# A change to a kernel

A Trainium2 kernel in raw Bass. Each change is traced through the code before it is run; then its result is given, and at the end why.

## The inputs

From the reference program:

~~~python
D_MODEL = 1024
BATCH = 1
SEQ = 256
DEPTH = 2
N_A_LAYERS = DEPTH // 2
N_B_LAYERS = DEPTH - N_A_LAYERS
A_CHUNK = 128
A_GROUPS = 8
A_WIDTH = 2 * D_MODEL
A_GROUP_DIM = A_WIDTH // A_GROUPS
B_HEADS = 16
B_HEAD_DIM = D_MODEL // B_HEADS
B_BLOCK = 256
B_TOPK = 3
B_QCHUNK = 32
N_EXPERTS = 64
TOP_K = 8
N_GROUPS = 8
TOPK_GROUPS = 4
EXPERT_DIM = 256
SHARED_DIM = 256
ROUTED_SCALE = 2.5
MOE_ROW_BLOCK = 128
RMS_EPS = 1e-6
LN_EPS = 1e-5
NEG_INF = -1e30
POOL_GROUPS = 4
POOL_GROUP_DIM = 128
POOL_WIDTH = POOL_GROUPS * POOL_GROUP_DIM
POOL_WINDOWS = (2, 4, 8, 16)
LRU_HEADS = 10
LRU_HEAD_DIM = 128
LRU_WIDTH = LRU_HEADS * LRU_HEAD_DIM
CONV_WIDTH = 4
LRU_C = 8.0
D_FF = 2816
EPS = 1e-6
IN_WIDTH = POOL_WIDTH + 2 * LRU_WIDTH + 2 * D_MODEL
_drawn_inputs = setup_inputs
def setup_inputs(seed=0):
    out = dict(first_inputs(seed))
    for name, value in second_inputs(seed + 1).items():
        if name != "x":
            out[name + "_2"] = value
    return out
def setup_inputs(seed=0):
    import zlib
    import numpy as np
    out = dict(_drawn_inputs(seed))
    spreads = {}
    factors = {'norm_mix': 8.0,
     'norm_ffn': 2.809,
     'a_b_in': 8.0,
     'a_ln_g': 8.0,
     'a_ln_b': 8.0,
     'a_b_s': 8.0,
     'kv_norm': 8.0,
     'kv_ada_b': 8.0,
     'norm_ffn1_2': 4.689,
     'norm_mix_2': 3.841,
     'pool_b_2': 54.765,
     'conv_b_2': 3.251,
     'lru_b_a_2': 48.228,
     'lru_b_x_2': 24.067,
     'norm_ffn2_2': 5.632,
     'final_norm_2': 8.777}
    for name, (base, spread) in spreads.items():
        noise = np.random.default_rng([zlib.crc32(name.encode()), seed]).standard_normal(out[name].shape)
        drawn = base * np.exp(spread * noise) if base else spread * noise
        out[name] = __import__('jax').numpy.asarray(drawn.astype(out[name].dtype))
    for name, factor in factors.items():
        out[name] = (out[name] * factor).astype(out[name].dtype)
    return out
~~~

## The kernel

This version passes the check below. Parts that the changes do not touch are left out, as marked.

~~~python
import math
from contextlib import ExitStack
import concourse.bass as bass
from concourse import mybir
F32 = mybir.dt.float32
F32R = mybir.dt.float32r
U32 = mybir.dt.uint32
ALU = mybir.AluOpType
ACT = mybir.ActivationFunctionType
AX = mybir.AxisListType
P = 128
D = 1024
K = D // P
S = 256
TT = S // P
W = 256
# ... lines 17 to 27 left out
OVER = 32
# ... lines 29 to 31 left out
FF_UNITS = 2816 // W
POOL_UNITS = 512 // W
LRU_UNITS = 1280 // W
# ... lines 35 to 47 left out
GM_UNITS = 24
# ... lines 49 to 52 left out
HALF = 512
RMS_EPS = 1e-6
LN_EPS = 1e-5
NEG = -1e30
GONE = -3e38
# ... lines 58 to 63 stand in the diff
    over = [("over", j) for j in range(OVER)]
    kinds = ["BB"] * 2 + ["BO", "BO", "BB"] * 14 + ["BO"] * 4
    pairs = [tuple((base if c == "B" else over).pop(0) for c in kind) for kind in kinds]
    assert not base and not over
# ... lines 68 to 88 left out
class Books:
    def __init__(self):
        self.n = {}
        self.at = {}
    def book(self, what, key, count=1):
        self.at[what, key] = self.n.get(what, 0)
        self.n[what] = self.at[what, key] + count
    def own(self, bk, key, count=1):
        self.book(bk, key, count)
        self.book("own" + bk, key, count)
    def pair(self, key, count, own=True):
        book = self.own if own else self.book
# ... lines 101 to 103 left out
        for bk in "GUBM":
            self.own(bk, "norm_" + NORMS[n])
    def row(self, key):
        for bk in "MB":
            self.own(bk, "row_" + key)
    def swiglu(self, key, groups):
        self.book("unit", key, 3 * groups)
        self.book("down", key, groups)
        self.book("G", key, groups)
        self.book("U", key, groups)
def pair_bank(f):
    return "GU"[f % 2]
def gate_bank(hd):
    return "UG"[hd % 2]
def book_all():
# ... lines 119 to 131 left out
    for m in range(2):
        b.norm(1 + 2 * m)
        key = f"moe{m}"
# ... lines 135 to 137 left out
        for f, bk in enumerate("UGB"):
# ... lines 139 to 148 left out
        if m == 0:
# ... lines 150 to 152 left out
            b.book("down", "at", 4)
            b.pair("qkv", 12, own=False)
            for bk, count in (("G", PAIRS), ("U", PAIRS), ("B", PAIRS // 2), ("M", PAIRS // 2)):
                b.own(bk, "heads", count)
            b.row("at")
# ... lines 158 to 164 stand in the diff
        b.pair(f"in_{l}", IN_FIRST, own=False)
        for bk in "MB":
            b.own(bk, f"pool_{l}")
        b.pair(f"gates_{l}", LH)
        for f in range(IN_FIRST, IN_UNITS):
# ... lines 170 to 176 stand in the diff
        for bk in "GUBM":
            b.book("own" + bk, f"turned_{l}")
# ... lines 179 to 185 stand in the diff
    for n in range(1, groups):
        order += [("gate", n), ("up", n), ("down", n - 1)]
    return order + [("down", groups - 1)]
# ... lines 189 to 195 left out
def build(nc, A, out):
    b = book_all()
    with ExitStack() as ctx:
# ... lines 199 to 203 left out
        def over(name, home, at, shape, dt=F32):
            return nc.alloc_sbuf_tensor_at(name, shape, dt, offset=place[home] + 4 * at)
        def sem(name):
            return ctx.enter_context(nc.semaphore(name))
# ... lines 208 to 210 left out
        h_hi = sb("h_hi", [P, K, S], F32R)
        h_lo = sb("h_lo", [P, K, S], F32R)
# ... lines 213 to 216 left out
        arena = sb("arena", [P, 16448])
        ident = sb("ident", [P, P])
        ones = sb("ones", [P, P])
        mask = sb("mask", [P, KEYS])
        diag = sb("diag", [P, TT, P])
# ... lines 222 to 228 left out
        before = sb("before", [P, P])
# ... lines 230 to 242 left out
        gains = sb("gains", [P, 11, K])
# ... lines 244 to 254 left out
        stat = sb("stat", [P, 64])
        nmax = sb("nmax", [P, 2, 16])
        late_col = sb("late_col", [P, K])
        eps = sb("eps", [P, 2])
        bank = {
            "Y": ctx.enter_context(nc.psum_tensor("Y", [P, TT, D], F32)),
            "G": ctx.enter_context(nc.psum_tensor("G", [P, 2, S], F32)),
            "U": ctx.enter_context(nc.psum_tensor("U", [P, 2, S], F32)),
            "B": ctx.enter_context(nc.psum_tensor("B", [P, 2, S], F32)),
            "M": ctx.enter_context(nc.psum_tensor("M", [P, 2, S], F32)),
        }
        Y = bank["Y"]
# ... lines 267 to 306 left out
        score_halves = area(1024, S)
        fold = area(16384, E)
# ... lines 309 to 314 stand in the diff
        assert place["part_hi"] == place["ring"] + 4 * RING * UNIT
        assert place["part_lo"] == place["part_hi"] + 4 * SPLIT * UNIT
        wide = over("wide", "ring", 0, [P, RING + 2 * SPLIT, UNIT])
# ... lines 318 to 350 left out
        otok = area(0, TT, D)
        gain_diag = area(0, D)
        gain_row = area(0, D)
        gm_diag = area(8192, D)
        scaled_y = h[:].rearrange("p k s -> p (k s)").rearrange("p (t d) -> p t d", t=TT)
# ... lines 356 to 361 stand in the diff
            return [(a, end) for end, a in sorted(ends)]
        def base_wide(m):
# ... lines 364 to 388 left out
        half_done = sem("half_done")
        gain_ready = sem("gain_ready")
        final_in = sem("final_in")
        filled = {n: sem("filled" + n) for n in "YGUBM"}
        drained = {n: sem("drained" + n) for n in "YGUBM"}
# ... lines 394 to 403 left out
        cact_ready = sem("cact_ready")
        x_ready = sem("x_ready")
# ... lines 406 to 411 stand in the diff
        pick_ready = sem("pick_ready")
        row_list = sem("row_list")
# ... lines 414 to 451 left out
        def arrival(n, turn=0):
            at = order.index(("unit", n)) if n < GM_UNITS else n + FIRST
            return at % RING, turn * (16 * PER_TURN // RING) + 16 * (at // RING + 1)
        def wait_done(eng, n, turn=0):
            eng.wait_ge(unit_done, turn * PER_TURN + (n + 1))
        def wait_full(eng, bk, key, i=0):
            eng.wait_ge(filled[bk], i + (b.at["own" + bk, key] + 1))
        def wait_pair_full(eng, key, f):
            wait_full(eng, pair_bank(f), key, f // 2)
        def wait_drained(eng, bk, key, i=0):
            eng.wait_ge(drained[bk], i + (b.at[bk, key] + 1))
        def wait_pair_drained(eng, key, f):
            wait_drained(eng, pair_bank(f), key, f // 2)
        def wait_free(eng, bk, key, i=0):
            n = i + b.at[bk, key]
            if not (isinstance(n, int) and n == 0):
                eng.wait_ge(drained[bk], n)
# ... lines 469 to 471 left out
        gm = [(ws, A["a_w_s"][0].rearrange("g t s -> t g s")),
              (bs, A["a_b_s"][0]),
              (bias_u[:], A["a_b_in"][0].rearrange("(a n p c) -> a p n c", a=2, p=P, c=2)[0])]
# ... lines 475 to 485 left out
        for at, name in ((2, "norm_ffn"), (5, "norm_ffn1_2"), (7, "norm_mix_2"), (9, "norm_ffn2_2")):
# ... lines 487 to 555 left out
            def swiglu(groups, gate, up, down, gate0=None, up0=None, down0=None):
                part = {"gate": (gate, K), "up": (up, K), "down": (down, 2)}
                first = {"gate": gate0 or gate, "up": up0 or up, "down": down0 or down}
                turns = (groups - 2) // GROUPS_PER_TURN
                seq = swiglu_order(groups)
                for p, n in seq[:5]:
                    load((first[p] if n == 0 else part[p][0])(n), part[p][1])
                at = state[0]
                with eng.Fori(0, turns) as i:
                    for j, (p, n) in enumerate(seq[5:5 + PER_TURN]):
                        load(part[p][0](i * GROUPS_PER_TURN + n), part[p][1], at + j, i)
                state[0] = at + turns * PER_TURN
                for p, n in seq[5 + turns * PER_TURN:]:
                    load(part[p][0](n), part[p][1])
# ... lines 570 to 658 left out
        def _(eng):
# ... lines 660 to 695 left out
            for m in range(LAYERS):
                def load_over(j, to, src, landing):
                    index = bass.IndirectOffsetOnAxis(ap=over_row[:, m, j:j + 1], axis=0)
# ... lines 699 to 712 left out
                for j in range(OVER):
                    if j + 1 < OVER:
                        load_over_wide(j + 1)
# ... lines 716 to 722 stand in the diff
                    rounded[0] += 1
                    if n >= b.n["unit"]:
                        continue
                    slot, landing = arrival(n, turn)
                    eng.wait_ge(landed[slot], landing)
# ... lines 728 to 745 stand in the diff
                for q, bk in enumerate("GUBM"):
                    wait_full(eng, bk, "norm_" + NORMS[n])
                    for dst, gain, shift in outs:
                        for c in range(2):
                            k = 2 * q + c
                            o = eng.activation(dst[:, k, :], bank[bk][:, c, :], ACT.Identity, scale=gain[:, k:k + 1],
                                               bias=shift[:, k:k + 1] if shift is not None else 0.0)
                    o.then_inc(drained[bk], 1)
            def vec(v):
                return ada[:, v * K:(v + 1) * K]
            def experts(m):
                key = f"moe{m}"
                coef_m, shift = coef[:, 1 + 2 * m], vec(3 + 6 * m)
                def gather_out(nb, f, bk="M"):
                    wait_full(eng, bk, f"{key}g{nb}_{f}")
                    for c in range(2):
                        k = 2 * f + c
                        o = eng.activation(gathered[nb % 2][:, k, :], bank[bk][:, c, :], ACT.Identity,
                                           scale=coef_m[:, k:k + 1], bias=shift[:, k:k + 1])
                    o.then_inc(drained[bk], 1)
# ... lines 766 to 797 left out
            def swiglu(key, groups):
                turns = (groups - 2) // GROUPS_PER_TURN
                silu_group(key, 0)
                silu_group(key, 1)
                with eng.Fori(0, turns) as i:
                    for g in range(GROUPS_PER_TURN):
                        silu_group(key, 2 + g, i)
                rounded[0] += (turns - 1) * PER_TURN
                for n in range(2 + turns * GROUPS_PER_TURN, groups):
                    silu_group(key, n)
# ... lines 808 to 855 left out
            for m in range(2):
# ... lines 857 to 872 left out
                if m == 0:
# ... lines 874 to 889 left out
                    def exponents(pair):
                        eng.wait_ge(nmax_ready, pair + 1)
                        q = pair % 2
                        for head in range(2):
                            for t in range(TT):
                                i = 2 * t + head
                                o = eng.activation(prob[:, q, head, spans[t]], smx[:, q, head, spans[t]], ACT.Exp,
                                                   bias=nmax[:, q, 4 + i:5 + i], accum_out=nmax[:, q, 8 + i:9 + i])
# ... lines 898 to 910 left out
                    def turned(pair):
                        for head, bk in enumerate("GU"):
                            wait_full(eng, bk, "heads", pair)
                            eng.activation(pt[:, pair % 2, head, :], bank[bk][:].rearrange("p a s -> p (a s)")[:, 0:KEYS],
                                           ACT.Copy).then_inc(drained[bk], 1)
                    def heads_out(pair):
                        bk = "BM"[pair % 2]
                        wait_full(eng, bk, "heads", pair // 2)
                        eng.activation(ot[:, pair, :], bank[bk][:, 0, :], ACT.Copy).then_inc(drained[bk], 1)
# ... lines 920 to 927 left out
                    heads_out(PAIRS - 2)
                    heads_out(PAIRS - 1)
# ... lines 930 to 944 stand in the diff
                    bk = pair_bank(f)
                    wait_done(eng, unit + f)
                    if f < 2:
                        eng.activation(pl0[:, 2 * f:2 * f + 2, PADP:], bank[bk][:], ACT.Copy).then_inc(drained[bk], 1)
                    elif f < 7:
                        g = 2 * (f - 2)
                        eng.activation(u_lru[:, g:g + 2, PADC:], bank[bk][:], ACT.Copy).then_inc(drained[bk], 1)
                    else:
                        g = 2 * (f - 7)
                        eng.activation(gl[:, g:g + 2, :], bank[bk][:], ACT.Gelu_apprx_tanh).then_inc(drained[bk], 1)
# ... lines 955 to 957 left out
                for hd in range(LH):
# ... lines 959 to 962 left out
                    eng.activation(ia[:, hd, :], bank[bk][:, 1, :], ACT.Sigmoid, bias=bx[:, l, hd:hd + 1])\
                       .then_inc(drained[bk], 1)
# ... lines 965 to 979 left out
                for j, bk in enumerate("GUBM"):
                    eng.activation(quarter(gpool, j), spread(j), ACT.Sigmoid).then_inc(drained[bk], 1)
                for q in range(4):
                    wait_done(eng, unit + IN_UNITS + 4 + q)
                    next_hi()
                    if q == 1:
                        eng.wait_ge(square_ready, l + 1)
                        eng.activation(tl, tl, ACT.Sqrt).then_inc(root_ready, 1)
                for j in range(4):
# ... lines 989 to 998 stand in the diff
        @block.tensor
        def _(eng):
            mm = eng.matmul
            def wait_unit(n, turn=0):
                eng.wait_ge(lo_ready, turn * PER_TURN + (n + 1))
                return part_hi[:, n % SPLIT, :], part_lo[:, n % SPLIT, :]
            def exact(out, w, x, start, stop, **more):
                mm(out, lhsT=w[0], rhs=x[0], start=start, stop=False, **more)
                mm(out, lhsT=w[0], rhs=x[1], start=False, stop=False, **more)
                return mm(out, lhsT=w[1], rhs=x[0], start=False, stop=stop, **more)
            def up_matmuls(parts, bk, stride2, ready=None, h_parts=(h_hi, h_lo), between=None):
                hi, lo = h_parts
                u = [view_a(p) for p in parts]
# ... lines 1012 to 1018 stand in the diff
                    if c == 0 and between is not None:
                        between()
                last.then_inc(unit_done, 1)
            def rows_matmuls(parts, bk, bias=None, ready=None, h_parts=(h_hi, h_lo)):
                hi, lo = h_parts
                u = [view_a(p) for p in parts]
                for t in range(TT):
                    ts = slice(t * P, (t + 1) * P)
                    if bias is not None:
                        row, bias_parts = bias
                        for i, v in enumerate(bias_parts):
                            mm(bank[bk][:, t, :], lhsT=row, rhs=v[:], start=(i == 0), stop=False)
                    for k in range(K):
                        if ready is not None and t == 0:
                            eng.wait_ge(h_ready, ready + k // 2 + 1)
# ... lines 1034 to 1036 left out
            def down_matmuls(parts, rows, first, end, to=None, halves=False):
                u = [view_b(p) for p in parts]
                for t in range(TT):
                    ts = slice(t * P, (t + 1) * P)
                    for half in range(2):
                        hs = slice(half * HALF, (half + 1) * HALF)
                        o = Y[:, t, hs] if to is None else to(2 * t + half)
# ... lines 1044 to 1050 stand in the diff
                eng.wait_ge(rows_ready, turn * GROUPS_PER_TURN + (n + 1))
                return lambda c: (rows_hi[:, n % 2, c, :], rows_lo[:, n % 2, c, :])
            def h_rows(q):
                return lambda c: (h_hi[:, 2 * q + c, :], h_lo[:, 2 * q + c, :])
            def norm_turn(n):
                i = TURNED.index(n)
                for t in range(TT):
                    eng.wait_ge(diag_ready, TT * i + t + 1)
                    for k in range(K):
                        bk = "GUBM"[k // 2]
                        if t == 0 and k % 2 == 0:
                            wait_free(eng, bk, "norm_" + NORMS[n])
                        o = mm(bank[bk][:, k % 2, t * P:(t + 1) * P], lhsT=x[:, t, k::K], rhs=diag[:, t, :], start=True,
# ... lines 1064 to 1069 stand in the diff
                    for q, bk in enumerate("GU"):
                        parts = wait_unit(unit0 + max(3 * n - 1, 0) + q, turn)
                        wait_free(eng, bk, key, turn * GROUPS_PER_TURN + n)
# ... lines 1073 to 1079 stand in the diff
                up_part(0, rdy=ready)
                group(1)
                turns = (groups - 2) // GROUPS_PER_TURN
                with eng.Fori(0, turns) as i:
                    for g in range(GROUPS_PER_TURN):
                        group(2 + g, i)
                for n in range(2 + turns * GROUPS_PER_TURN, groups):
                    group(n)
                down_part(groups - 1, end=True)
            def experts(m, ready):
# ... lines 1090 to 1112 left out
                def shared_down(rows, parts, n):
                    t, half = n // 2, n % 2
                    ts, hs = slice(t * P, (t + 1) * P), slice(half * HALF, (half + 1) * HALF)
# ... lines 1116 to 1183 left out
                            last = mm(bank["G"][rows], lhsT=gathered[p // 2 % 2][:, k, at:at + SLOTS], rhs=units[tile][:, :, k, :],
                                      start=(k == 0), stop=(k == K - 1), skip_group_check=True)
# ... lines 1186 to 1345 left out
            for m in range(2):
# ... lines 1347 to 1389 left out
                def turn(pair):
# ... lines 1391 to 1397 left out
                def values(pair):
# ... lines 1399 to 1409 left out
                    last.then_inc(filled[bk], 1)
                for pair in range(PAIRS):
                    if pair + 2 < PAIRS:
                        scores(pair + 2)
                    turn(pair)
                    if pair >= 1:
                        values(pair - 1)
                values(PAIRS - 1)
                for q in range(4):
# ... lines 1419 to 1428 stand in the diff
                    if f < IN_FIRST:
# ... lines 1430 to 1436 stand in the diff
                        for n, bk in enumerate("MB"):
                            wait_free(eng, bk, f"pool_{l}")
                            for c in range(2):
                                g = 2 * n + c
                                last = mm(bank[bk][:, c, :], lhsT=poolw[:, g, :], rhs=pools_of(g), start=True, stop=True)
                            last.then_inc(filled[bk], 1)
                        for hd in range(LH):
# ... lines 1444 to 1447 left out
                            mm(bank[bk][:, 1, :], lhsT=wx[:, hd, :], rhs=vconv[:, hd, :], start=True, stop=True)\
                                .then_inc(filled[bk], 1)
                for bk in "GUBM":
                    wait_free(eng, bk, f"gp_{l}")
                for q in range(4):
                    down_matmuls(wait_unit(unit + 12 + q), h_rows(q), q == 0, q == 3, spread)
                for q in range(4):
                    down_matmuls(wait_unit(unit + 16 + q), h_rows(q), q == 0, q == 3)
                down = b.at["down", f"mix_{l}"]
                for bk in "GUBM":
                    wait_free(eng, bk, f"yp_{l}")
                for q in range(POOL_UNITS):
                    down_matmuls(wait_unit(unit + 20 + q), split_rows(down + q), q == 0, q == POOL_UNITS - 1, spread)
                wait_drained(eng, "Y", f"gl_{l}")
                for q in range(LRU_UNITS):
                    down_matmuls(wait_unit(unit + 22 + q), split_rows(down + 2 + q), q == 0, q == LRU_UNITS - 1,
                                 halves=q == LRU_UNITS - 1)
                for t in range(TT):
                    eng.wait_ge(sum_ready, TT * l + t + 1)
                    for k in range(K):
                        bk = "GUBM"[k // 2]
                        if t == 0 and k % 2 == 0:
                            wait_drained(eng, bk, f"yp_{l}")
                        o = eng.transpose(bank[bk][:, k % 2, t * P:(t + 1) * P], gpool[:, t, k::K], ident[:])
# ... lines 1472 to 1480 stand in the diff
            def link(ins):
                steps[0] += 1
                ins.then_inc(dve_step, 1)
                eng.wait_ge(dve_step, steps[0])
# ... lines 1485 to 1506 left out
            def next_lo(count=1, turn=0, shared=True):
                for _ in range(count):
                    n = split_off[0]
                    split_off[0] += 1
                    if n >= b.n["unit"]:
                        continue
                    slot, _ = arrival(n)
                    eng.wait_ge(hi_ready, turn * PER_TURN + (n + 1))
                    eng.tensor_tensor(part_lo[:, n % SPLIT, :], ring[:, slot, :], part_hi[:, n % SPLIT, :].bitcast(F32),
                                      ALU.subtract).then_inc(lo_ready, 1)
                    if shared and n < 2 * ADA_MORE and n % 2 == 0:
                        add_share(ADA_FIRST + n // 2)
            def split(src, n, read=None, turn=0):
# ... lines 1520 to 1524 left out
                eng.tensor_tensor(rows_lo[:, n % 2], src, hi.bitcast(F32), ALU.subtract).then_inc(rows_ready, 1)
            def split_h(src, key, hi=h_hi, lo=h_lo):
                halves = []
                for q, bk in enumerate("GUBM"):
                    part = slice(2 * q, 2 * q + 2)
                    if key is None:
                        eng.wait_ge(query_out, q + 1)
                    else:
                        wait_drained(eng, bk, key)
                    halves.append(mark(eng.tensor_copy(hi[:, part, :], src[:, part, :])))
                    if q:
                        lo_h(src, q - 1, halves, hi, lo)
                lo_h(src, 3, halves, hi, lo)
            def lo_h(src, q, halves, hi, lo):
                part = slice(2 * q, 2 * q + 2)
                eng.wait_ge(dve_step, halves[q])
                eng.tensor_tensor(lo[:, part, :], src[:, part, :], hi[:, part, :].bitcast(F32), ALU.subtract)\
                   .then_inc(h_ready, 1)
            def norm_scale(n, tiles=(1,)):
                for t in tiles:
                    eng.wait_ge(rms_ready, TT * n + t + 1)
# ... lines 1546 to 1573 stand in the diff
                i4 = turn * GROUPS_PER_TURN
                next_lo(1, turn)
                wait_drained(eng, "G", key, i4 + n)
                wait_done(eng, b.at["unit", key] + max(3 * n, 1), turn)
                eng.wait_ge(rows_ready, i4 + (b.at["down", key] + n))
                eng.tensor_tensor(hidden, silu, bank["U"][:], ALU.mult).then_inc(drained["U"], 1)
# ... lines 1580 to 1582 left out
            def swiglu(key, groups):
                turns = (groups - 2) // GROUPS_PER_TURN
                hidden_group(key, 1)
                with eng.Fori(0, turns) as i:
                    for g in range(GROUPS_PER_TURN):
                        hidden_group(key, 2 + g, i)
                split_off[0] += (turns - 1) * PER_TURN
                for n in range(2 + turns * GROUPS_PER_TURN, groups):
                    hidden_group(key, n)
            def add_late(n):
                dst, q = share(n // 4), n % 4
                for c in range(2):
                    eng.wait_ge(late_in[c], 16 * (n - FIRST + 1))
                    scale = cact[:, 2 * q + c:2 * q + c + 1]
# ... lines 1597 to 1650 left out
                    eng.scalar_tensor_tensor(out=swi[:, 2 + p % 2, :], in0=bank["G"][:, 1, :], scalar=slot_gate[:, p % 2:p % 2 + 1],
                                             in1=swi[:, p % 2, :], op0=ALU.mult, op1=ALU.mult).then_inc(drained["G"], 1)
# ... lines 1653 to 1826 left out
            for g in range(CHUNK_GROUPS):
# ... lines 1828 to 1831 left out
                eng.tensor_tensor(uu, uu, bank[bk][:], ALU.mult).then_inc(drained[bk], 1)
# ... lines 1833 to 1838 left out
                if g == 4:
                    eng.wait_ge(small_in, small_total)
# ... lines 1841 to 1847 stand in the diff
                key = f"moe{m}"
                norm_scale(1 + 2 * m)
# ... lines 1850 to 1940 left out
                for q in range(4):
                    wait_drained(eng, "B", "heads", q)
                    wait_drained(eng, "M", "heads", q)
                    split(ot[:, 2 * q:2 * q + 2, :], b.at["down", "at"] + q, b.at["unit", "at"] + 12 + q - 2 if q >= 2 else None)
                    if q in (1, 2):
# ... lines 1946 to 1972 stand in the diff
                next_lo()
                for f in range(2):
                    wait_pair_drained(eng, f"in_{l}", f)
                src = pl0
                for n in range(4):
# ... lines 1978 to 1980 left out
                    src = dst
# ... lines 1982 to 2004 left out
                unit, down = b.at["unit", f"mix_{l}"], b.at["down", f"mix_{l}"]
# ... lines 2006 to 2047 left out
                for j, bk in enumerate("GUBM"):
                    wait_drained(eng, bk, f"gp_{l}")
                    eng.tensor_tensor(quarter(gpool, j), quarter(gpool, j), spread(j), ALU.mult).then_inc(drained[bk], 1)
# ... lines 2051 to 2054 left out
                wait_drained(eng, "Y", f"gl_{l}")
                for bk in "GUBM":
                    wait_drained(eng, bk, f"yp_{l}")
                eng.wait_ge(half_done, b.at["half", f"lru_{l}"] + 1)
                for t in range(TT):
# ... lines 2060 to 2064 left out
                    eng.tensor_tensor(gpool[:, t, :], gpool[:, t, :], glru[:, t, :], ALU.add).then_inc(sum_ready, 1)
                for q, bk in enumerate("GUBM"):
                    wait_full(eng, bk, f"turned_{l}")
# ... lines 2068 to 2081 stand in the diff
                eng.scalar_tensor_tensor(out=otok[:, t, :], in0=x[:, t, :], scalar=rms[:, t:t + 1], in1=final_row,
                                         op0=ALU.mult, op1=ALU.mult).then_inc(out_ready, 1)
# ... lines 2084 to 2106 left out
~~~

## The check

Each version is built for the chip and then run in the instruction-level simulator with its race detector on. The run must end, and the outputs must be finite and agree with the reference within bounds. A version can fail by a data race, a semaphore race, a deadlock, NaN or inf, wrong values, a read of memory that it has not written, or a refusal by the build. The simulator fills memory that was never written with NaN and refuses most reads of bytes that still belong to an earlier tile.

## Change 1, to the kernel above

~~~diff
--- before.py
+++ after.py
@@ -58,6 +58,7 @@
 TOP = 3e38
 UPDATES = ["gm", "moe0", "at", "moe1", "fin", "ffn1_0", "mix_0", "ffn2_0", "ffn1_1", "mix_1", "ffn2_1"]
 NORMS = ["in"] + UPDATES
+SCALED = [n for n in range(5, len(NORMS) - 1)]
 TURNED = [n for n in range(len(NORMS)) if NORMS[n] not in ("moe1", "ffn2_1")]
 def moe_pairs():
     base = [("base", e) for e in range(E)]
@@ -158,7 +159,7 @@
     for l in range(LAYERS):
         b.norm(5 + 3 * l)
         b.swiglu(f"ffn1_{l}", FF_UNITS)
-        b.book("half", f"ffn1_{l}")
+        b.book("half", f"ffn1_{l}", 3)
         b.norm(6 + 3 * l)
         b.book("unit", f"mix_{l}", IN_UNITS + 8 + POOL_UNITS + LRU_UNITS + 4)
         b.book("down", f"mix_{l}", 2 + 5 + 4)
@@ -170,7 +171,7 @@
             b.book(pair_bank(f), f"in_{l}_{f}")
         b.book("Y", f"gl_{l}")
         b.book("half", f"lru_{l}")
-        b.book("half", f"mix_{l}")
+        b.book("half", f"mix_{l}", 3)
         for bk in "GUBM":
             b.book(bk, f"gp_{l}")
             b.book(bk, f"yp_{l}")
@@ -179,7 +180,7 @@
             b.book(bk, f"turned_{l}", 0)
         b.norm(7 + 3 * l)
         b.swiglu(f"ffn2_{l}", FF_UNITS)
-        b.book("half", f"ffn2_{l}")
+        b.book("half", f"ffn2_{l}", 3)
     return b
 def swiglu_order(groups):
     order = [("gate", 0), ("up", 0)]
@@ -309,6 +310,9 @@
         over_rank = area(896, TT, OVER)
         over_gate = area(960, TT, OVER)
         moe_bias, moe_row = area(1024, D), area(2048, D)
+        scaled_hi = over("scaled_hi", "h", 0, [P, TT, D], F32R)
+        scaled_lo = over("scaled_lo", "arena", 4096, [P, TT, D], F32R)
+        turn_ident = over("turn_ident", "diag", 0, [P, P], F32R)
         xr_hi = over("xr_hi", "h", 0, [P, TT, K, P], F32R)
         xr_lo = over("xr_lo", "arena", 14336, [P, TT, K, P], F32R)
         gathered = [over("gathered0", "h_hi", 0, [P, K, S]), over("gathered1", "h_lo", 0, [P, K, S])]
@@ -356,6 +360,7 @@
         final_row = area(3072, D)
         squares = stat[:, 56:58]
         rms = stat[:, 58:60]
+        half_square = stat[:, 62:64]
         def ring_pairs(m):
             r0 = (b.at["unit", f"moe{m}"] + 3 + FIRST) % RING
             ends = [(max((a - r0) % RING, (a + 1 - r0) % RING), a) for a in (0, 2)]
@@ -406,6 +411,12 @@
         sq_done = sem("sq_done")
         query_out = sem("query_out")
         rms_ready = sem("rms_ready")
+        x_half = sem("x_half")
+        root_over = sem("root_over")
+        scaled_round = sem("scaled_round")
+        scaled_ready = sem("scaled_ready")
+        out_round = sem("out_round")
+        turn_ready = sem("turn_ready")
         out_ready = sem("out_ready")
         route_consts = sem("route_consts")
         taken_ready = sem("taken_ready")
@@ -716,7 +727,7 @@
                     load_over_down(j)
         @block.scalar
         def _(eng):
-            rounded = [0]
+            rounded, squared = [0], [0]
             def next_hi(count=1, turn=0):
                 for _ in range(count):
                     n = rounded[0]
@@ -728,18 +739,53 @@
                     if n >= SPLIT:
                         eng.wait_ge(unit_done, turn * PER_TURN + (n - SPLIT + 1))
                     eng.activation(part_hi[:, n % SPLIT, :], ring[:, slot, :], ACT.Copy).then_inc(hi_ready, 1)
+            def square(src, junk, to):
+                squared[0] += 1
+                eng.activation(junk, src, ACT.Square, accum_out=to).then_inc(sq_done, 1)
+                eng.wait_ge(sq_done, squared[0])
             def norm_squares(n):
                 eng.activation(stat[:, 60:61], eps[:, 0:1], ACT.Sqrt)
                 for t in range(TT):
                     if n == 0:
                         eng.wait_ge(x_in, 16)
+                    elif n <= 5:
+                        eng.wait_ge(x_ready, TT * (n - 1) + t + 1)
                     else:
-                        eng.wait_ge(x_ready, TT * (n - 1) + t + 1)
-                    eng.activation(h[:, 4 * t:4 * t + 4, :].rearrange("p k s -> p (k s)"), x[:, t, :], ACT.Square,
-                                   accum_out=squares[:, t:t + 1]).then_inc(sq_done, 1)
-                    eng.wait_ge(sq_done, TT * n + t + 1)
+                        eng.wait_ge(x_half, 4 * (n - 6) + 2 * t + 2)
+                    square(x[:, t, :], h[:, 4 * t:4 * t + 4, :].rearrange("p k s -> p (k s)"), squares[:, t:t + 1])
                     eng.activation(rms[:, t:t + 1], squares[:, t:t + 1], ACT.Sqrt, bias=eps[:, 0:1], scale=1.0 / D)\
                        .then_inc(rms_ready, 1)
+            def scaled_out(n, t):
+                eng.wait_ge(root_over, TT * SCALED.index(n) + t + 1)
+                for half in range(2):
+                    hs = slice(half * HALF, (half + 1) * HALF)
+                    eng.activation(scaled_hi[:, t, hs], x[:, t, hs], ACT.Identity, scale=rms[:, t:t + 1]).then_inc(scaled_round, 1)
+            def norm_halves(n):
+                eng.activation(stat[:, 60:61], eps[:, 0:1], ACT.Sqrt)
+                for t in range(TT):
+                    for half in range(2):
+                        if n == 5:
+                            eng.wait_ge(x_ready, TT * (n - 1) + t + 1)
+                        else:
+                            eng.wait_ge(x_half, 4 * (n - 6) + 2 * t + half + 1)
+                        hs = slice(half * HALF, (half + 1) * HALF)
+                        junk = h[:, 4 * t + 2 * half:4 * t + 2 * half + 2, :].rearrange("p k s -> p (k s)")
+                        square(x[:, t, hs], junk, half_square[:, t:t + 1] if half == 0 else squares[:, t:t + 1])
+                        if half == 0:
+                            squared[0] += 1
+                            eng.activation(half_square[:, t:t + 1], half_square[:, t:t + 1], ACT.Identity, bias=eps[:, 0:1],
+                                           scale=1.0 / D).then_inc(sq_done, 1)
+                            if t:
+                                scaled_out(n, 0)
+                    eng.activation(rms[:, t:t + 1], squares[:, t:t + 1], ACT.Sqrt, bias=half_square[:, t:t + 1], scale=1.0 / D)\
+                       .then_inc(rms_ready, 1)
+                scaled_out(n, 1)
+            def gained_out(n, gain):
+                for q, bk in enumerate("GUBM"):
+                    wait_full(eng, bk, "norm_" + NORMS[n])
+                    for c in range(2):
+                        k = 2 * q + c
+                        eng.activation(h_hi[:, k, :], bank[bk][:, c, :], ACT.Identity, scale=gain[:, k:k + 1]).then_inc(out_round, 1)
             def norm_out(n, outs, coefs=0):
                 if coefs:
                     eng.wait_ge(coef_ready, coefs)
@@ -930,15 +976,15 @@
                     next_hi(3)
             norm_squares(4)
             for l in range(LAYERS):
-                norm_squares(5 + 3 * l)
-                norm_out(5 + 3 * l, [(h, gains[:, 5 + l], None)])
+                norm_halves(5 + 3 * l)
+                gained_out(5 + 3 * l, gains[:, 5 + l])
                 next_hi()
                 eng.dma_start(wa, A["lru_w_a_2"][l].rearrange("a d e -> d a e")).then_inc(lru_in, 16)
                 eng.dma_start(wx, A["lru_w_x_2"][l].rearrange("a d e -> d a e")).then_inc(lru_in, 16)
                 eng.dma_start(poolw[:], A["pool_w_2"][l].rearrange("a d e -> d a e")).then_inc(lru_in, 16)
                 swiglu(f"ffn1_{l}", FF_UNITS)
-                norm_squares(6 + 3 * l)
-                norm_out(6 + 3 * l, [(h, gains[:, 7 + l], None)])
+                norm_halves(6 + 3 * l)
+                gained_out(6 + 3 * l, gains[:, 7 + l])
                 next_hi()
                 unit = b.at["unit", f"mix_{l}"]
                 def projected(f):
@@ -989,10 +1035,10 @@
                     last = eng.activation(quarter(glru, j), quarter(Y, j), ACT.Sigmoid)
                 last.then_inc(drained["Y"], 1)
                 next_hi(POOL_UNITS + LRU_UNITS + 4 - 1)
-                norm_squares(7 + 3 * l)
+                norm_halves(7 + 3 * l)
                 if l == LAYERS - 1:
                     eng.dma_start(final_row, A["final_norm_2"].partition_broadcast(P)).then_inc(final_in, 16)
-                norm_out(7 + 3 * l, [(h, gains[:, 9 + l], None)])
+                gained_out(7 + 3 * l, gains[:, 9 + l])
                 next_hi()
                 swiglu(f"ffn2_{l}", FF_UNITS)
             norm_squares(11)
@@ -1012,7 +1058,9 @@
                 for c in range(2):
                     cs = slice(c, None, 2) if stride2 else slice(c * P, (c + 1) * P)
                     for k in range(K):
-                        if ready is not None and c == 0:
+                        if isinstance(ready, str) and c == 0:
+                            wait_drained(eng, "GUBM"[k // 2], "norm_" + ready)
+                        elif ready is not None and c == 0:
                             eng.wait_ge(h_ready, ready + k // 2 + 1)
                         last = exact(bank[bk][:, c, :], [v[:, k, cs] for v in u], (hi[:, k, :], lo[:, k, :]),
                                      k == 0, k == K - 1)
@@ -1044,7 +1092,9 @@
                         for c in range(2):
                             hi, lo = rows(c)
                             last = exact(o, (hi[:, ts], lo[:, ts]), [v[:, c, hs] for v in u], first and c == 0, end and c == 1)
-                    if halves and t == 0:
+                        if halves == "each" and (t, half) != (1, 1):
+                            last.then_inc(half_done, 1)
+                    if halves is True and t == 0:
                         last.then_inc(half_done, 1)
                 last.then_inc(unit_done, 1)
             def split_rows(n, turn=0):
@@ -1064,6 +1114,19 @@
                                stop=True)
                         if t == 1 and k % 2:
                             o.then_inc(filled[bk], 1)
+            def scaled_turn(n):
+                i = SCALED.index(n)
+                for t in range(TT):
+                    eng.wait_ge(scaled_ready, TT * i + t + 1)
+                    for k in range(K):
+                        bk = "GUBM"[k // 2]
+                        if t == 0 and k % 2 == 0:
+                            wait_free(eng, bk, "norm_" + NORMS[n])
+                        o = bank[bk][:, k % 2, t * P:(t + 1) * P]
+                        mm(o, lhsT=scaled_hi[:, t, k::K], rhs=turn_ident[:], start=True, stop=False)
+                        last = mm(o, lhsT=scaled_lo[:, t, k::K], rhs=turn_ident[:], start=False, stop=True)
+                        if t == 1 and k % 2:
+                            last.then_inc(filled[bk], 1)
             def swiglu(key, groups, ready):
                 unit0 = b.at["unit", key]
                 def up_part(n, turn=0, rdy=None):
@@ -1073,7 +1136,7 @@
                         up_matmuls(parts, bk, True, rdy if q == 0 else None)
                 def down_part(n, turn=0, end=False):
                     parts = wait_unit(unit0 + 3 * n + 4 - end * 2, turn)
-                    down_matmuls(parts, split_rows(b.at["down", key] + n, turn), n == 0, end, halves=end)
+                    down_matmuls(parts, split_rows(b.at["down", key] + n, turn), n == 0, end, halves="each" if end else False)
                 def group(n, turn=0):
                     up_part(n, turn)
                     down_part(n - 1, turn)
@@ -1419,10 +1482,11 @@
                     if q == 3:
                         row_fill("at")
                     down_matmuls(wait_unit(at0 + 12 + q), split_rows(b.at["down", "at"] + q), q == 0, q == 3, halves=q == 3)
+            eng.wait_ge(turn_ready, 1)
             for l in range(LAYERS):
-                norm_turn(5 + 3 * l)
-                swiglu(f"ffn1_{l}", FF_UNITS, 4 * (5 + 3 * l))
-                norm_turn(6 + 3 * l)
+                scaled_turn(5 + 3 * l)
+                swiglu(f"ffn1_{l}", FF_UNITS, NORMS[5 + 3 * l])
+                scaled_turn(6 + 3 * l)
                 unit = b.at["unit", f"mix_{l}"]
                 for f in range(IN_UNITS):
                     parts = wait_unit(unit + f)
@@ -1430,7 +1494,7 @@
                         wait_pair_free(eng, f"in_{l}", f)
                     else:
                         wait_free(eng, pair_bank(f), f"in_{l}_{f}")
-                    up_matmuls(parts, pair_bank(f), False, 4 * (6 + 3 * l) if f == 0 else None)
+                    up_matmuls(parts, pair_bank(f), False, NORMS[6 + 3 * l] if f == 0 else None)
                     if f == IN_FIRST - 1:
                         eng.wait_ge(lru_in, 48 * (l + 1))
                         eng.wait_ge(pooled_ready, l + 1)
@@ -1472,9 +1536,10 @@
                         if t == 1 and k % 2:
                             o.then_inc(filled[bk], 1)
                 for q in range(4):
-                    down_matmuls(wait_unit(unit + 27 + q), split_rows(down + 7 + q), q == 0, q == 3, halves=q == 3)
-                norm_turn(7 + 3 * l)
-                swiglu(f"ffn2_{l}", FF_UNITS, 4 * (7 + 3 * l))
+                    down_matmuls(wait_unit(unit + 27 + q), split_rows(down + 7 + q), q == 0, q == 3,
+                                 halves="each" if q == 3 else False)
+                scaled_turn(7 + 3 * l)
+                swiglu(f"ffn2_{l}", FF_UNITS, NORMS[7 + 3 * l])
         @block.vector
         def _(eng):
             steps = [0]
@@ -1546,28 +1611,60 @@
                     link(eng.reciprocal(rms[:, t:t + 1], rms[:, t:t + 1]))
                     if n in TURNED:
                         eng.tensor_scalar(diag[:, t, :], ident[:], rms[:, t:t + 1], None, ALU.mult).then_inc(diag_ready, 1)
+            def root_inverse(n, t):
+                eng.wait_ge(rms_ready, TT * n + t + 1)
+                eng.reciprocal(rms[:, t:t + 1], rms[:, t:t + 1]).then_inc(root_over, 1)
+            def scaled_rest(n, t):
+                i = TT * SCALED.index(n) + t
+                eng.wait_ge(root_over, i + 1)
+                for half in range(2):
+                    hs = slice(half * HALF, (half + 1) * HALF)
+                    eng.wait_ge(scaled_round, 2 * i + half + 1)
+                    o = eng.scalar_tensor_tensor(out=scaled_lo[:, t, hs], in0=x[:, t, hs], scalar=rms[:, t:t + 1],
+                                                 in1=scaled_hi[:, t, hs].bitcast(F32), op0=ALU.mult, op1=ALU.subtract)
+                o.then_inc(scaled_ready, 1)
+            def gained_rest(n, gain):
+                for q, bk in enumerate("GUBM"):
+                    wait_full(eng, bk, "norm_" + NORMS[n])
+                    for c in range(2):
+                        k = 2 * q + c
+                        eng.wait_ge(out_round, K * SCALED.index(n) + k + 1)
+                        o = eng.scalar_tensor_tensor(out=h_lo[:, k, :], in0=bank[bk][:, c, :], scalar=gain[:, k:k + 1],
+                                                     in1=h_hi[:, k, :].bitcast(F32), op0=ALU.mult, op1=ALU.subtract)
+                    o.then_inc(drained[bk], 1)
+            def update_halves(key, norm, last_unit, gain):
+                for t in range(TT):
+                    for half in range(2):
+                        hs = slice(half * HALF, (half + 1) * HALF)
+                        if (t, half) == (1, 1):
+                            if norm in SCALED:
+                                root_inverse(norm, 0)
+                            wait_done(eng, last_unit)
+                        else:
+                            eng.wait_ge(half_done, b.at["half", key] + 2 * t + half + 1)
+                        eng.scalar_tensor_tensor(out=x[:, t, hs], in0=Y[:, t, hs], scalar=gain, in1=x[:, t, hs], op0=ALU.mult,
+                                                 op1=ALU.add).then_inc(x_half, 1)
+                if norm in SCALED:
+                    scaled_rest(norm, 0)
+                    root_inverse(norm, 1)
+                    scaled_rest(norm, 1)
             def spread_gain(gain, to=gain_diag):
                 col = gain.unsqueeze(1).broadcast_to([P, P, K])
                 eng.tensor_tensor(to.rearrange("p (q k) -> p q k", k=K),
                                   ident[:].unsqueeze(2).broadcast_to([P, P, K]), col, ALU.mult).then_inc(gain_ready, 1)
-            def update(key, norm, last_unit, gain, row=None):
-                if row is not None:
-                    for half, bk in enumerate("MB"):
-                        wait_full(eng, bk, "row_" + row)
-                        eng.tensor_copy(gain_row[:, half * HALF:(half + 1) * HALF], bank[bk][:].rearrange("p a s -> p (a s)"))\
-                           .then_inc(drained[bk], 1)
-                    for bk in "MB":
-                        wait_drained(eng, bk, "row_" + row)
+            def update(key, norm, last_unit):
+                for half, bk in enumerate("MB"):
+                    wait_full(eng, bk, "row_" + key)
+                    eng.tensor_copy(gain_row[:, half * HALF:(half + 1) * HALF], bank[bk][:].rearrange("p a s -> p (a s)"))\
+                       .then_inc(drained[bk], 1)
+                for bk in "MB":
+                    wait_drained(eng, bk, "row_" + key)
                 eng.wait_ge(half_done, b.at["half", key] + 1)
                 for t in range(TT):
                     if t:
                         wait_done(eng, last_unit)
-                    if row is None:
-                        eng.scalar_tensor_tensor(out=x[:, t, :], in0=Y[:, t, :], scalar=gain, in1=x[:, t, :], op0=ALU.mult,
-                                                 op1=ALU.add).then_inc(x_ready, 1)
-                    else:
-                        link(eng.tensor_tensor(scaled_y[:, t, :], Y[:, t, :], gain_row, ALU.mult))
-                        eng.tensor_tensor(x[:, t, :], x[:, t, :], scaled_y[:, t, :], ALU.add).then_inc(x_ready, 1)
+                    link(eng.tensor_tensor(scaled_y[:, t, :], Y[:, t, :], gain_row, ALU.mult))
+                    eng.tensor_tensor(x[:, t, :], x[:, t, :], scaled_y[:, t, :], ALU.add).then_inc(x_ready, 1)
                     if t == 0:
                         norm_scale(norm, (0,))
             def hidden_group(key, n, turn=0):
@@ -1841,7 +1938,7 @@
                     modulation("ada_gm")
                     spread_gain(vec(2), gm_diag)
             next_lo()
-            update("gm", 1, GM_UNITS - 1, None, "gm")
+            update("gm", 1, GM_UNITS - 1)
             modulation("ada_ffn")
             coefficient(1, 2, 4)
             for m in range(2):
@@ -1946,27 +2043,24 @@
                         next_lo()
                     if q == 1:
                         spread_gain(vec(8))
-                update("at", 3, b.at["unit", "at"] + 15, None, "at")
+                update("at", 3, b.at["unit", "at"] + 15)
             eng.wait_ge(final_in, 16)
             for t in range(TT):
                 norm_scale(4, (t,))
                 eng.scalar_tensor_tensor(out=x[:, t, :], in0=x[:, t, :], scalar=rms[:, t:t + 1], in1=final_row,
                                          op0=ALU.mult, op1=ALU.mult).then_inc(x_ready, 1)
-            norm_scale(5, (0,))
-            next_lo()
+            eng.tensor_copy(turn_ident[:], ident[:]).then_inc(turn_ready, 1)
+            for t in range(TT):
+                root_inverse(5, t)
+                scaled_rest(5, t)
             for l in range(LAYERS):
-                norm_scale(5 + 3 * l)
-                if l:
-                    next_lo()
-                split_h(h, "norm_" + NORMS[5 + 3 * l])
-                next_lo()
+                gained_rest(5 + 3 * l, gains[:, 5 + l])
+                next_lo(2)
                 hidden_group(f"ffn1_{l}", 0)
                 swiglu(f"ffn1_{l}", FF_UNITS)
-                update(f"ffn1_{l}", 6 + 3 * l, b.at["unit", f"ffn1_{l}"] + 3 * FF_UNITS - 1, 0.5)
-                norm_scale(6 + 3 * l)
-                next_lo()
-                split_h(h, "norm_" + NORMS[6 + 3 * l])
-                next_lo()
+                update_halves(f"ffn1_{l}", 6 + 3 * l, b.at["unit", f"ffn1_{l}"] + 3 * FF_UNITS - 1, 0.5)
+                gained_rest(6 + 3 * l, gains[:, 7 + l])
+                next_lo(2)
                 for buf in (pl0, pl1, pl2):
                     link(eng.memset(buf[:, :, 0:PADP], 0.0))
                 link(eng.memset(u_lru[:, :, 0:PADC], 0.0))
@@ -2068,14 +2162,12 @@
                     split(bank[bk][:], down + 7 + q, unit + 25 + q)
                     if q in (1, 2):
                         next_lo(3 if q == 1 else 1)
-                update(f"mix_{l}", 7 + 3 * l, b.at["unit", f"mix_{l}"] + 30, 1.0)
-                norm_scale(7 + 3 * l)
-                next_lo()
-                split_h(h, "norm_" + NORMS[7 + 3 * l])
-                next_lo()
+                update_halves(f"mix_{l}", 7 + 3 * l, b.at["unit", f"mix_{l}"] + 30, 1.0)
+                gained_rest(7 + 3 * l, gains[:, 9 + l])
+                next_lo(2)
                 hidden_group(f"ffn2_{l}", 0)
                 swiglu(f"ffn2_{l}", FF_UNITS)
-                update(f"ffn2_{l}", 8 + 3 * l, b.at["unit", f"ffn2_{l}"] + 3 * FF_UNITS - 1, 0.5)
+                update_halves(f"ffn2_{l}", 8 + 3 * l, b.at["unit", f"ffn2_{l}"] + 3 * FF_UNITS - 1, 0.5)
             norm_scale(11)
             eng.wait_ge(final_in, 32)
             for t in range(TT):
~~~

### Trace

1. Hunks in order.
- `SCALED = range(5, len(NORMS) - 1)`: NORMS has 12 names, so SCALED holds 5 to 10.
- `half` bookings for ffn1, mix and ffn2 become 3.
- New overlays: `scaled_hi` on `h`, `scaled_lo` at arena 4096, `turn_ident` on `diag`. New column pair `half_square = stat[:, 62:64]`.
- New semaphores: `x_half`, `root_over`, `scaled_round`, `scaled_ready`, `out_round`, `turn_ready`.
- Scalar: `square` counts `sq_done`; `norm_halves`, `scaled_out` and `gained_out` replace `norm_squares`/`norm_out` for norms 5 to 10. Norm 11 keeps `norm_squares`.
- Tensor: `up_matmuls` accepts a string `ready`; `down_matmuls` accepts `"each"`; `scaled_turn` replaces `norm_turn` for 5 to 10.
- Vector: `root_inverse`, `scaled_rest`, `gained_rest` and `update_halves` are new; `update` loses its gain path; `norm_scale` calls for 5 to 10 go, and the one for 11 stays.

2. `half_done` counts. With `"each"`, the producer increments at (0,0), (0,1), (1,0), which is 3 and matches the booking of 3. The consumer waits `b.at["half", key] + 2 * t + half + 1`, that is at+1, at+2, at+3, and (1,1) uses `wait_done(eng, last_unit)`. The old `True` callers ("gm", "at", lru) use `halves is True` with `q == 3`-style booleans, so they still increment once. Each Y half is 512 fp32, exactly one bank, so vector reads of one half meet tensor writes only in other banks.

3. `x_half` counts. Each `update_halves` gives 4, in the order norms 6, 7, 8, 9, 10, 11. `norm_halves(6)` waits 1, 2, 3, 4; norm 8 waits 9 to 12; `norm_squares(11)` waits 4*5+2 = 22 and then 24, the total of six updates. Norm 5 waits `x_ready` 9 and 10, given by the "fin" scaling. All are met.

4. Can scalar and vector wait on each other in `update_halves`? For norm 6, vector does (0,0), (0,1), (1,0), then `root_inverse(6, 0)` waits `rms_ready` 13. Scalar needs `x_half` 1 and 2 for that, which are already given. Scalar then squares (1,0) on `x_half` 3 and enters `scaled_out(6, 0)`, waiting `root_over` 3; vector gives it before `wait_done`. Vector then does (1,1), and scalar continues on `x_half` 4. `scaled_rest(6,0)` waits `scaled_round` 2*2+1 = 5 and 6: norm 5 gave four, so these are met. There is no cycle.

5. Mean square. `square` waits for its own `sq_done`. The Identity writes `half_square = sum0/D + eps`, counted by `squared[0] += 1`; the second `square` waits for a total that includes it. The Sqrt then takes `squares/D + half_square`, which is the right sum. Whether other code uses stat 62:64 lies in lines left out.

6. `h` is both junk and `scaled_hi`. For t=1, half 0, the junk is floats 1024..1535, `scaled_out(n,0)` writes 0..1023, the half 1 junk is 1536..2047, and then `scaled_out(n,1)` writes 1024..2047. `square` waited before that last write, so scalar's own writes are ordered. The next norm's junk comes after `gained_out` waited `filled` on all four banks, which the tensor engine gives after reading `scaled_hi` and after `scaled_ready` from vector. That closes the reuse.

7. `turn_ident` on `diag`. The last norm to use `diag` is norm 3 (4 is not in TURNED), and the later `norm_scale` calls, 4 and 11, do not write `diag`. The copy gives `turn_ready` and the tensor engine waits 1 before `scaled_turn`. Both matmul operands are F32R. `start=True, stop=False`, then `start=False`, follows the Trainium skill's PSUM page on accumulation groups: the pair completes in its column range before the next group starts in that bank.

8. `scaled_lo`, arena 4096..6143. `final_row` ends at 4096, and `otok` covers 0..2047, so these do not meet it. Where the mix buffers sit in the arena is left out; no finding can rest on it.

9. `gained_rest` and `gained_out` share a bank. Vector reads `bank[bk][:, 0, :]` after `out_round` K*i+2q+1 while scalar may still read `bank[bk][:, 1, :]`. Each bank tensor is [P, 2, 256] fp32, 2 KiB, one bank. The Trainium skill's PSUM page says that a ScalarE read and a VectorE read of one bank × quadrant together raise a collision. On the chip this is a hazard that nothing orders. Both accesses are reads, so as a data race it has no writer; the printed check does not settle whether the simulator counts it. It stays a possible fault.

10. `drained` for the norms now comes from vector, once per bank, after the scalar reads through `out_round`. `up_matmuls` with a string waits `wait_drained(eng, "GUBM"[k // 2], "norm_" + ready)` for c == 0; for c == 1 the `elif` is false. h_hi is ordered through `out_round`, h_lo through `drained`. `next_lo` counts match: one before plus one after `split_h` became `next_lo(2)`.

11. Who inverts rms for norm 11? The old `update(f"ffn2_{l}", 8 + 3 * l, ...)` at l=1 called `norm_scale(norm, (0,))` after t=0, inverting `rms[:, 0:1]`. The following `norm_scale(11)` has the default `tiles=(1,)` and inverts only column 1. In the new `update_halves`, every `root_inverse` stands under `if norm in SCALED`; SCALED ends at 10, so for norm 11 neither tile is inverted there. The kept `norm_scale(11)` still does tile 1 only.

12. Can something else invert column 0 before use? After `norm_scale(11)` come `eng.wait_ge(final_in, 32)`, `for t in range(TT):` and immediately the multiply `otok[:, t, :] = x * rms[:, t:t+1] * final_row`. The hunk is contiguous and no line lies between. Scalar's `norm_squares(11)` leaves `rms[:, 0] = Sqrt(squares/D + eps)`. So tokens 0 to 127 are multiplied by the root instead of divided by it: wrong by the factor mean square + eps, which is 1 only by accident after six residual updates.

13. Is that read ordered? Vector waited `rms_ready` 24 in `norm_scale(11)`, and scalar gave 23 for column 0 earlier, so the column is written and finite. The symptom is wrong numbers, not a race or NaN.

14. Weighing: the missing tile 0 inverse of norm 11 is certain on every schedule. The read-read bank overlap of step 9 would be met earlier if the simulator counted it, but it is only possible. The forecast is finite output with the first 128 rows wrong.

Verdict before the run: it gives wrong values (chance of passing: 3 in 100).

### Result

The version failed with a data race.

~~~text
PsumBankConflict: PSUM bank conflict (core 0): DVE READ(G) and the earlier Activation READ(G) both use PSUM bank 4, partitions 0-31, and nothing orders them: the earlier instruction is Activation instruction #945 and engine DVE is only synchronized with Activation instructions through #944.
Prior Instruction I-4289 : ACT Activation out=[dt.float32r@h_hi_set+256:[[2048, 128], [1, 256]]] in=[dt.float32@G_set+256:[[512, 128], [1, 256]], 0, dt.float32@gains_set+41:[[88, 128], [1, 1]], 0] func=ActivationFunctionType.Identity  update:S[out_round]++1
Current Instruction I-24679 : DVE TensorScalarPtr wait:S[out_round]>=1 out=[dt.float32r@h_lo_set:[[2048, 128], [1, 256]]] in=[dt.float32@G_set:[[512, 128], [1, 256]], dt.float32@gains_set+40:[[88, 128], [1, 1]], dt.float32@h_hi_set:[[2048, 128], [1, 256]]] op0=AluOpType.mult reverse0=False op1=AluOpType.subtract reverse1=False apply_transpose=False is_tensor_scalar_addr=False is_scalar_tensor_tensor=True is_tensor_tensor_scan=False negate_second_output=False 
~~~

## Trying a fix

Step 9 found this fault: Activation #945 is `gained_out` reading `G_set+256` (k = 1), while `gained_rest`, waiting only for `out_round` 1, reads `G_set` (k = 0). Vector must wait for both scalar reads per bank. Step 11's missing norm 11 tile 0 inverse also needs mending.

~~~diff
--- before.py
+++ after.py
@@ -1629,5 +1629,5 @@
                     for c in range(2):
                         k = 2 * q + c
-                        eng.wait_ge(out_round, K * SCALED.index(n) + k + 1)
+                        eng.wait_ge(out_round, K * SCALED.index(n) + 2 * q + 2)
                         o = eng.scalar_tensor_tensor(out=h_lo[:, k, :], in0=bank[bk][:, c, :], scalar=gain[:, k:k + 1],
                                                      in1=h_hi[:, k, :].bitcast(F32), op0=ALU.mult, op1=ALU.subtract)
@@ -2169,5 +2169,5 @@
                 swiglu(f"ffn2_{l}", FF_UNITS)
                 update_halves(f"ffn2_{l}", 8 + 3 * l, b.at["unit", f"ffn2_{l}"] + 3 * FF_UNITS - 1, 0.5)
-            norm_scale(11)
+            norm_scale(11, (0, 1))
             eng.wait_ge(final_in, 32)
             for t in range(TT):
~~~

Each bank's first vector read now follows both scalar reads; scalar gives `out_round` without waiting for vector there, so no cycle arises. `norm_scale(11, (0, 1))` inverts both columns after `rms_ready` 23 and 24 and writes no `diag`, since 11 is not in `TURNED`. The remaining risk is a second fault hidden by the early stop, chiefly the left-out use of arena 4096 to 6143 or of `stat[:, 62:64]`. Chance of passing: 77 in 100.

The patched version passed the check.

The run confirms that the patched kernel passes in the simulator, the patched version not having been run on a chip. The wait for 2q + 2 cures the bank fault; the overlap of VectorE's first read with ScalarE's second read in each bank is given up. The `norm_scale(11, (0, 1))` hunk holds in the printed lines, but no run tested it alone. It inverts tile 0 only after the whole last update. The left-out uses of arena 4096 to 6143 and of `stat[:, 62:64]`, which the try names as a risk, cannot be checked in the printed lines; only the passing run speaks for them.

## Why change 1 failed

The rule, in the message and on the Trainium skill's PSUM page, goes by bank and quadrant: different columns do not help, and reads against reads count. Before the change only ScalarE read the banks at these norms, in `norm_out`; VectorE split from `h`. On the chip the fault is real wherever the two reads overlap in time: that page reports such reads raising the collision and returning wrong data.

The trace in hindsight. Step 9 named the very pair, cited the page, then discounted it: "Both accesses are reads, so as a data race it has no writer". The page includes reads against reads, so the step should have ended as a finding. Step 14 then ranked it as only possible, below a fault in the final output, which is met last.

The second fault, steps 11 to 13, holds in the printed code: norm 11 is outside `SCALED`, so no line of the failing version inverts `rms[:, 0:1]` for that norm. No run shows it alone; the patched version inverts both columns.

Step 10 counted the scalar reads as done through `out_round`, which is right for `drained`, since it comes after the c = 1 wait; it does not cover the c = 0 read.

To carry over. When a change lets ScalarE and VectorE both read one PSUM bank, check that each read is ordered against every other engine's read in that bank and quadrant, different columns included; a semaphore per block does not order the next block.
